# A change to a kernel

A Trainium2 kernel in raw Bass. Each change is traced through the code before it is run; then its result is given, and at the end why.

## The inputs

From the reference program:

~~~python
D_MODEL = 1024
BATCH = 1
SEQ = 256
DEPTH = 2
HEAD_DIM = 64
HEADS_PER_GROUP = 8
DILATION_GROUPS = ((128, 1), (512, 4), (2048, 16))
N_GROUPS = len(DILATION_GROUPS)
N_ATTN_HEADS = N_GROUPS * HEADS_PER_GROUP
QKV_WIDTH = N_ATTN_HEADS * HEAD_DIM
ATTN_OUT = HEADS_PER_GROUP * HEAD_DIM
CONV_WIDTH = D_MODEL
CONV_K = 3
D_FF = ((8 * D_MODEL // 3) + 127) // 128 * 128
IN_WIDTH = 3 * QKV_WIDTH + 3 * CONV_WIDTH + 2 * D_MODEL
NUM_BUCKETS = 32
MAX_DISTANCE = 2048
BLOCK = 128
N_SUB = 3
EPS = 1e-6
NEG_INF = -1e30
DEPTH_2 = 1
CHUNK = 64
N_HEADS = 16
N_KV_HEADS = 4
WINDOW = 128
WINDOW_CHUNKS = WINDOW // CHUNK
N_BUCKETS = 32
MAX_DISTANCE_2 = 128
LRU_WIDTH = D_MODEL
LRU_BLOCKS = 16
LRU_BLOCK = LRU_WIDTH // LRU_BLOCKS
CONV_WIDTH_2 = 4
LRU_C = 8.0
D_FF_2 = 2816
RMS_EPS = 1e-6
Q_W = N_HEADS * HEAD_DIM
KV_W = N_KV_HEADS * HEAD_DIM
IN_W = Q_W + 2 * KV_W + 2 * LRU_WIDTH
N_BRANCHES = 2
NEG_INF_2 = -1e30
_drawn_inputs = setup_inputs
def setup_inputs(seed=0):
    out = dict(first_inputs(seed))
    for name, value in second_inputs(seed + 1).items():
        if name != "x":
            out[name + "_2"] = value
    return out
def setup_inputs(seed=0):
    import zlib
    import numpy as np
    out = dict(_drawn_inputs(seed))
    spreads = {}
    factors = {'rg_a_b_2': 4.374, 'attn_sinks_2': 8.0, 'ffn2_post_g_2': 3.552}
    for name, (base, spread) in spreads.items():
        noise = np.random.default_rng([zlib.crc32(name.encode()), seed]).standard_normal(out[name].shape)
        drawn = base * np.exp(spread * noise) if base else spread * noise
        out[name] = __import__('jax').numpy.asarray(drawn.astype(out[name].dtype))
    for name, factor in factors.items():
        out[name] = (out[name] * factor).astype(out[name].dtype)
    return out
~~~

## The kernel

This version passes the check below. Parts that the changes do not touch are left out, as marked.

~~~python
import math
from contextlib import ExitStack
import concourse.bass as bass
from concourse import mybir
F32 = mybir.dt.float32
F32R = mybir.dt.float32r
ALU = mybir.AluOpType
ACT = mybir.ActivationFunctionType
AX = mybir.AxisListType.X
P = 128
T = 256
D = 1024
KC = D // P
FF = 2816
UC = 256
NG = FF // UC
DEPTH = 2
HD = 64
QKV = 1536
EPS = 1e-6
NEG = -1e30
ADA_UNITS = 3 * D // UC
STAGES = ("ffn", "mix1", "ffn", "ffn", "mix1", "ffn", "ffn", "mix2", "ffn")
UNITS = {"ffn": 3 * NG, "mix1": 48, "mix2": 34}
BASE = [sum(UNITS[k] for k in STAGES[:s]) for s in range(len(STAGES))]
NORMS = len(STAGES)
STEPS = 16
TAIL_AT1, TAIL_AT2 = 30, 14
V_ADA = 0
V_NORM = 72
V_C = 120
V_CONV = 200
V_FINAL = 248
V_G2 = 256
V_CONV2 = 304
V_CONVB2 = 336
V_BA = 344
V_BX = 352
V_LAM = 360
V_BG = 368
def up_unit(i, kh):
    return kh if i == 0 else 3 * i - 1 + kh
def down_unit(i):
    return 3 * i + 4 if i < NG - 1 else 3 * NG - 1
def is_up(s, k):
    return STAGES[s] == "ffn" and k not in [down_unit(i) for i in range(NG)]
def slot_tables():
    slot, prev, full, last = [], [], [], {}
    raws = [32, 32, 32]
    for s, kind in enumerate(STAGES):
        for k in range(UNITS[kind]):
            n = len(slot)
            if kind == "ffn" and k % 4 == 3 or kind != "ffn" and k == UNITS[kind] - 1:
                c = 3
            else:
                c = min(range(3), key=lambda q: last.get(q, -1))
            slot.append(c)
            prev.append(last.get(c, -1))
            last[c] = n
            raws[n % 3] += 32 if is_up(s, k) else 16
            full.append(raws[n % 3])
    return slot, prev, full
SLOT, PREV, RAW_FULL = slot_tables()
# ... lines 64 to 80 stand in the diff
    for s in range(NORMS):
        for t in range(2):
            ev += [("f", s, t)] if s == 5 else []
            ev += [("p", s, t)] if s >= 6 else []
            ev += [("n", s + 1, t)] if s < 8 else []
    return {e: i for i, e in enumerate(ev)}
STAT = stat_events()
def x_ready(s, t, h, final=False):
    c = 4 * s + (4 if s > 5 else 0)
    if s == 5:
        return c + 4 * t + (2 if final else 0) + h + 1
    return c + 2 * t + h + 1
def build(nc, a, out):
    ctx = ExitStack()
    with ctx:
        def sb(name, shape, dt=F32, where=None):
            return (where or ctx).enter_context(nc.sbuf_tensor(name, shape, dt))
        def sem(name):
            return ctx.enter_context(nc.semaphore(name))
        scr1 = nc.dram_tensor("bias_lines_1", (24, 384), F32, kind="Internal").ap()
        scr2 = nc.dram_tensor("bias_lines_2", (16, 384), F32, kind="Internal").ap()
        raw = sb("raw", [P, 4, 2048])
        hi = sb("hi", [P, 3, 2048], F32R)
        lo = sb("lo", [P, 3, 2048], F32R)
        x = sb("x", [P, 2, D])
        nh = sb("nh", [P, KC, T], F32R)
        nl = sb("nl", [P, KC, T], F32R)
        acc = sb("acc", [P, 3 * D])
        cH = sb("cH", [P, KC, T], F32R)
        cL = sb("cL", [P, KC, T], F32R)
        gate_b = sb("gate_b", [P, D])
        f1 = sb("f1", [P, 512])
        f2 = sb("f2", [P, 512])
        f3 = sb("f3", [P, 512])
        cpad = sb("cpad", [P, 2, T + 4])
        oH1 = sb("oH1", [P, 4, T], F32R)
        oL1 = sb("oL1", [P, 4, T], F32R)
        ident = sb("ident", [P, P])
        ones = sb("ones", [P, 1])
        vec = sb("vec", [P, 384])
        cs = sb("cs", [P, KC])
        cwl = sb("cwl", [P, 24])
        z8 = sb("z8", [P, KC])
        eps = sb("eps", [P, 2])
        spare = sb("spare", [P, 1])
        rstd = sb("rstd", [P, len(STAT)])
        negm = sb("negm", [P, 4, 2])
        ssum = sb("ssum", [P, 4, 2])
        rinv = sb("rinv", [P, 2])
        nsink = sb("nsink", [P, 16])
# ... lines 131 to 274 left out
                h = s // 2
                return [(q1, g * 4 + h // 2, (h % 2) * HD, k1, g * 4 + h // 2, g * 512 + h * HD)
                        for g in range(3)]
            hp = s // 2
            kv = hp // 2
            return [(q2, hp, e * HD, k2 if kv % 2 == e else k2s, kv // 2, kv * HD)
                    for e in range(2)]
        def width(s):
            return P if s % 2 == 0 else 2 * P
        def d_ready(eng, s, t, h):
            if (t, h) == (1, 1):
                eng.wait_ge(unit_done, BASE[s] + UNITS[STAGES[s]])
            else:
                eng.wait_ge(d_done, 3 * s + 2 * t + h + 1)
        block = ctx.enter_context(nc.Block())
        @block.sync
        def _(sp):
            def load(n, *srcs):
                if n >= 3:
                    sp.wait_ge(lo_done, n - 2)
                elif n == 1:
                    sp.wait_ge(ada_p, 3)
                else:
                    sp.wait_ge(ada_d, 3 + n // 2)
                dst = raw[:, n % 3, :].rearrange("p (k f) -> p k f", k=srcs[0].shape[1])
                w = srcs[0].shape[2]
                for g, src in enumerate(srcs):
                    sp.dma_start(dst[:, :, g * w:(g + 1) * w], src).then_inc(raw_full[n % 3], 16)
            def load_ada(unit):
                if unit is None:
                    return
                p, u = unit
                n = ada_no(p, u)
                if n:
                    sp.wait_ge(ada_used, n)
                else:
                    sp.wait_ge(ada_p, 4)
                sp.dma_start(raw[:, 3, :].rearrange("p (k f) -> p k f", k=KC),
                             ada_v[p // 3][:, :, (p % 3) * 3 * D + u * UC:(p % 3) * 3 * D + (u + 1) * UC])\
                    .then_inc(raw_full[3], 16)
            def ffn(s, g_v, u_v, d_v):
                b = BASE[s]
                mid, end = ffn_ada(s)
                def up(i, kh):
                    rows_, c = slice(4 * kh, 4 * kh + 4), slice(i * UC, (i + 1) * UC)
                    load(b + up_unit(i, kh), g_v[:, rows_, c], u_v[:, rows_, c])
                up(0, 0)
                up(0, 1)
                up(1, 0)
                up(1, 1)
                load(b + down_unit(0), d_v[0])
                for i in range(NG):
                    load_ada(mid[i])
                    if i + 2 < NG:
                        up(i + 2, 0)
                        up(i + 2, 1)
                    elif i + 2 == NG:
                        load(b + down_unit(NG - 1), d_v[NG - 1])
                    load_ada(end[i])
                    if i + 2 < NG:
                        load(b + down_unit(i + 1), d_v[i + 1])
            def tail(s, at, units, srcs, wo, ada):
                for n, (kind, j) in enumerate(units):
                    view, c0, w = srcs[kind]
                    load(BASE[s] + at + n, view[:, :, c0 + j * w:c0 + (j + 1) * w])
                    if ada and 2 <= n <= 12 and n % 2 == 0:
                        load_ada((ada, 5 + n // 2))
                for j in range(4):
                    load(BASE[s] + at + len(units) + j, wo[:, 2 * j:2 * j + 2, :])
            def mixer(s, l):
                b = BASE[s]
# ... lines 346 to 360 stand in the diff
                     {"ga": (win_v[l], 3 * QKV + 4 * D, UC), "ya": (wao_v[l], 0, 512),
                      "gc": (win_v[l], 3 * QKV + 3 * D, UC), "yc": (wco_v[l], 0, UC)}, wo_v[l], s + 1)
            for u in range(8):
                c = u % 4
                if u >= 4:
                    if c % 2:
                        sp.wait_ge(ada_p, c // 2 + 1)
                    else:
                        sp.wait_ge(ada_d, c // 2 + 1)
                sp.dma_start(raw[:, c, :].rearrange("p (k f) -> p k f", k=KC),
                             ada_v[0][:, :, u * UC:(u + 1) * UC]).then_inc(raw_full[c], 16)
            for l in range(DEPTH):
                ffn(3 * l, wg_v[2 * l], wu_v[2 * l], wd_v[2 * l])
                mixer(3 * l + 1, l)
                ffn(3 * l + 2, wg_v[2 * l + 1], wu_v[2 * l + 1], wd_v[2 * l + 1])
            ffn(6, *[v[0] for v in ffn2_v[0]])
            for n, c in enumerate([5, 0, 1, 2, 3, 4, 6, 10, 7, 11, 8, 12, 9, 13]):
                load(BASE[7] + n, win2_v[0][:, :, c * UC:(c + 1) * UC])
            tail(7, TAIL_AT2, TAIL2,
                 {"ga": (wgate2_v[0], D, UC), "ya": (wao2_v[0], 0, UC), "gc": (wgate2_v[0], 0, UC),
                  "yc": (wlru_v[0], 0, UC)}, wo2_v[0], None)
            ffn(8, *[v[0] for v in ffn2_v[1]])
            for t in range(2):
                for h in range(2):
                    sp.wait_ge(x_done, x_ready(8, t, h))
                    sp.dma_start(out[t * P:(t + 1) * P, h * 512:(h + 1) * 512], x[:, t, h * 512:(h + 1) * 512])\
                        .then_inc(out_full, 16)
            sp.wait_ge(out_full, 64)
        @block.gpsimd
        def _(gp):
            gp.memset(ident[:, :], 0.0).then_inc(const_done, 1)
            gp.memset(ones[:, :], 1.0).then_inc(const_done, 1)
            gp.memset(ones_w[:, :], 1.0).then_inc(ones_rdy, 1)
            gp.memset(eps[:, 0:1], EPS).then_inc(const_done, 1)
            gp.memset(eps[:, 1:2], 4 * EPS).then_inc(const_done, 1)
            gp.memset(z8[:, :], 0.0).then_inc(const_done, 1)
            gp.memset(cpad[:, :, 0:4], 0.0).then_inc(const_done, 1)
            gp.wait_ge(const_done, 6)
            gp.memset(relt1[32:33, :], 1.0).then_inc(const_done, 1)
            gp.wait_ge(const_done, 7)
            gp.affine_select(out=ident[:, :], in_=ident[:, :], compare_op=ALU.not_equal, fill=1.0,
                             base=0, pattern=[[-1, P]], channel_multiplier=1).then_inc(const_done, 1)
            def load_gate(s):
                if s:
                    gp.wait_ge(x_done, x_ready(s - 1, 1, 1))
                if s < 6:
                    l, sub = divmod(s, 3)
                    src = a["ada_b"][l:l + 1, sub * 3 * D + 2 * D:sub * 3 * D + 3 * D]
                else:
                    src = a[("ffn1_post_g_2", "mix_post_g_2", "ffn2_post_g_2")[s - 6]]
                gp.dma_start(gate_b[:, :], src.to_broadcast([P, D])).then_inc(gb_full, 16)
# ... lines 412 to 449 left out
        def _(act):
            A = nc.scalar.activation
            def split(n):
                act.wait_ge(raw_full[n % 3], RAW_FULL[n])
                if PREV[n] >= 0:
                    act.wait_ge(unit_done, PREV[n] + 1)
                A(parts_of(n)[0], raw[:, n % 3, :], ACT.Copy).then_inc(hi_done, 1)
# ... lines 457 to 500 left out
            def change(s, between, behind):
                Aq = s + 1
                for t in range(2):
                    if s == 5:
                        row_std(("f", s, t), half_of(t), lambda h: act.wait_ge(x_done, x_ready(s, t, h)), 1.0)
                    if s >= 6:
                        row_std(("p", s, t), lambda h: PC[:, t * D + h * 512:t * D + (h + 1) * 512],
                                lambda h: d_ready(act, s, t, h), 1.0 if s == 7 else 4.0)
                    if s < 8:
                        norm_x(Aq, t, lambda h: act.wait_ge(x_done, x_ready(s, t, h, True)))
                        if t == 0:
                            between()
                        apply(Aq, t)
                if s < 8:
                    behind()
            def ffn(s, fo):
                b = BASE[s]
                def silu(i, t):
                    if t:
                        after(b + up_unit(i, 1))
                    else:
                        act.wait_ge(gu0_done, fo * NG + i + 1)
                    A(sg[:, t, :], pair(i)[:, t * 512:t * 512 + UC], ACT.Silu).then_inc(sil_done, 1)
                def hidden(i):
                    act.wait_ge(hT_done, (fo * NG + i) * 2 + 2)
                    if i > 1:
                        after(b + down_unit(i - 2))
                    A(by_tile(hid(cH, i)), turned(i), ACT.Copy).then_inc(hH_done, 2)
                def hidden_tile(i, t):
                    act.wait_ge(hT_done, (fo * NG + i) * 2 + t + 1)
# ... lines 531 to 535 left out
                for i in range(1, NG):
                    split(b + 3 * i + 2)
                    hidden(i - 1)
                    if i < NG - 1:
# ... lines 540 to 545 left out
                silu(NG - 1, 0)
                silu(NG - 1, 1)
                A(spare[:, :], eps[:, 0:1], ACT.Sqrt)
                hidden_tile(NG - 1, 0)
                if s < 8:
                    split(b + 34)
                hidden_tile(NG - 1, 1)
# ... lines 553 to 576 left out
            def tail(s, at, units, banks, to_gate, gbias, mH, m32, n0, per_chunk):
                b = BASE[s] + at
                for n, (kind, j) in enumerate(units):
# ... lines 580 to 592 left out
                    elif kind == "yc":
# ... lines 594 to 598 left out
                split(b + len(units) + 3)
            def mixer_behind(s):
                def behind():
                    A(spare[:, :], eps[:, 0:1], ACT.Silu)
                    split(BASE[s] + 2)
                return behind
# ... lines 605 to 641 left out
            def mixer(s, l):
                b = BASE[s]
# ... lines 644 to 689 left out
            def wo_between(s):
                def between():
                    split(BASE[s + 1])
                    split(BASE[s + 1] + 1)
                return between
            def nothing():
                pass
            for l in range(DEPTH):
                s = 3 * l
                ffn(s, 2 * l)
                change(s, nothing, lambda: split(BASE[s + 1] + 2))
                mixer(s + 1, l)
                change(s + 1, wo_between(s + 1), mixer_behind(s + 2))
                ffn(s + 2, 2 * l + 1)
                change(s + 2, nothing, mixer_behind(s + 3))
            ffn(6, 4)
            change(6, nothing, lambda: split(BASE[7] + 2))
            b = BASE[7]
            for n in range(6):
# ... lines 709 to 711 left out
                elif n:
# ... lines 713 to 715 left out
            def lru(j, stage):
# ... lines 717 to 720 left out
                elif stage == 1:
# ... lines 722 to 763 left out
            change(7, wo_between(7), mixer_behind(8))
            ffn(8, 5)
            change(8, nothing, nothing)
        @block.vector
        def _(dve):
            V = nc.vector
            def split(n):
                dve.wait_ge(hi_done, n + 1)
                h, l = parts_of(n)
                V.tensor_tensor(l, raw[:, n % 3, :], h.bitcast(F32), ALU.subtract).then_inc(lo_done, 1)
# ... lines 774 to 784 left out
            def ada(unit):
                if unit is not None:
                    ada_unit(unit[1] * UC, 3, (ada_no(*unit) + 3) * 16, ada_used)
# ... lines 788 to 796 left out
            def gates_in(p):
                dve.wait_ge(gate_mm, p + 1)
                dve.wait_ge(gb_full, (p + 1) * 16)
                V.tensor_tensor(gate_b[:, 0:512], PB[:, 0:512], gate_b[:, 0:512], ALU.add)
                V.tensor_tensor(gate_b[:, 512:1024], PB[:, 512:1024], gate_b[:, 512:1024], ALU.add)\
                    .then_inc(gate_rdy, 1)
# ... lines 803 to 813 left out
                for h in range(2):
                    V.tensor_scalar(xn[:, h * 512:(h + 1) * 512], x[:, t, h * 512:(h + 1) * 512], rs, None, ALU.mult)\
                        .then_inc(xn_done, 1)
            def apply(Aq, t):
                ub = norm_tiles(Aq)[1]
                gain, shift = gains(Aq)
                dve.wait_ge(tn_done, 4 * Aq + 2 * t + 2)
                for c in range(4, KC):
                    src = PC[:, t * D + c * P:t * D + (c + 1) * P]
                    if shift is None:
                        i = V.tensor_scalar(ub[:, c, :], src, gain[:, c:c + 1], None, ALU.mult)
                    else:
                        i = V.tensor_scalar(ub[:, c, :], src, gain[:, c:c + 1], shift[:, c:c + 1], ALU.mult, ALU.add)
                    if c % 2:
                        i.then_inc(ud_done, 1)
                dve.drain()
                for j in range(4):
                    dve.wait_ge(nh_done, Aq * 8 + t * 4 + j + 1)
                    V.tensor_tensor(nl[:, 2 * j:2 * j + 2, t * P:(t + 1) * P], ub[:, 2 * j:2 * j + 2, :],
                                    nh[:, 2 * j:2 * j + 2, t * P:(t + 1) * P].bitcast(F32), ALU.subtract)\
                        .then_inc(nl_done, 1)
            def add_gated(s, t):
                for h in range(2):
                    xh = x[:, t, h * 512:(h + 1) * 512]
                    d_ready(dve, s, t, h)
                    dve.drain()
                    V.tensor_tensor(f1[:, :], PC[:, t * D + h * 512:t * D + (h + 1) * 512],
                                    gate_b[:, h * 512:(h + 1) * 512], ALU.mult)
                    dve.drain()
                    V.scalar_tensor_tensor(xh, f1[:, :], 1.0 if STAGES[s] == "mix1" else 0.5, xh,
                                           ALU.mult, ALU.add).then_inc(x_done, 1)
            def final_norm(t):
                rs = recip(("f", 5, t))
                if t == 0:
                    dve.wait_ge(fin_full, 16)
                for h in range(2):
                    xh = x[:, t, h * 512:(h + 1) * 512]
                    V.scalar_tensor_tensor(xh, xh, rs, final_b[:, h * 512:(h + 1) * 512], ALU.mult, ALU.mult)\
                        .then_inc(x_done, 1)
            def add_postnorm(s, t):
                rs = recip(("p", s, t))
                if t == 0:
                    dve.wait_ge(gb_full, (s + 1) * 16)
                for h in range(2):
                    xh = x[:, t, h * 512:(h + 1) * 512]
                    d_ready(dve, s, t, h)
                    dve.drain()
                    V.scalar_tensor_tensor(f1[:, :], PC[:, t * D + h * 512:t * D + (h + 1) * 512], rs,
# ... lines 862 to 868 stand in the diff
                        early()
                    if s < 6:
# ... lines 871 to 876 stand in the diff
                        normed(Aq, t)
                        if t == 0:
                            between()
                            if Aq < 6:
                                mods(Aq)
                        apply(Aq, t)
                if s < 8:
                    behind()
            def ffn(s, fo, first=None):
                b = BASE[s]
                mid, end = ffn_ada(s)
                def mult(i, t):
                    dve.wait_ge(sil_done, (fo * NG + i) * 2 + t + 1)
                    V.tensor_tensor(hs[:, t, :], pair(i)[:, t * 512 + UC:(t + 1) * 512], sg[:, t, :], ALU.mult)\
                        .then_inc(h32_done, 1)
                def low(i):
                    dve.wait_ge(hH_done, (fo * NG + i) * 2 + 2)
                    V.tensor_tensor(by_tile(hid(cL, i)), turned(i), by_tile(hid(cH, i)).bitcast(F32), ALU.subtract)\
                        .then_inc(hL_done, 2)
                def low_tile(i, t):
                    dve.wait_ge(hH_done, (fo * NG + i) * 2 + t + 1)
                    V.tensor_tensor(by_tile(hid(cL, i))[:, t], turned(i)[:, t], by_tile(hid(cH, i))[:, t].bitcast(F32),
                                    ALU.subtract).then_inc(hL_done, 1)
                split(b + 3)
                if first is not None:
                    first()
# ... lines 903 to 914 stand in the diff
                        gates_in(s)
                    split(b + 3 * i + 4)
                    ada(end[i])
                split(b + 32)
                low(NG - 2)
                if s < 8:
                    split(b + 33)
                mult(NG - 1, 0)
                mult(NG - 1, 1)
                low_tile(NG - 1, 0)
                return lambda: low_tile(NG - 1, 1)
            def tick(blk, st0, s0, k, buse, n=4):
                if k < n:
                    s = s0 + k
                    pr, w = len(parts(blk, s)), width(s)
                    h = s // 2
                    dve.wait_ge(sc_done, st0 + s + 1)
                    if s % 2 == 0:
                        dve.wait_ge(b_full[h % 2], (buse + h // 2 + 1) * 16)
                    if s >= 2:
                        dve.wait_ge(t_done, st0 + s - 1)
                    L = S[:, s % 2, 0:pr * w].rearrange("p (g n) -> p g n", g=pr)
                    b = B[:, h % 2, 0:pr * 256].rearrange("p (g n) -> p g n", g=pr)
                    if blk == 2 and s % 2 == 0:
                        V.memset(b[0:64, :, 0:64], NEG)
                        V.memset(b[64:128, :, 192:256], NEG)
                        dve.drain()
                    sc = SC[:, 0:pr * w].rearrange("p (g n) -> p g n", g=pr) if blk == 1 \
                        else SC.rearrange("p (g n) -> p g n", g=2)[:, :, 0:w]
                    V.tensor_tensor(L, sc,
                                    b[:, :, ::-1] if w == 256 else b[:, :, 127::-1], ALU.add)
                    dve.drain()
                    if blk == 1:
                        V.reduce_max(negm[:, s % 4, 0:1], S[:, s % 2, 0:pr * w], AX, negate=True)\
                            .then_inc(lg_done, 1)
                    else:
                        V.reduce_max(negm[:, s % 4, :], L, AX, negate=True)
                        dve.drain()
                        V.tensor_tensor(negm[:, s % 4, :], negm[:, s % 4, :], nsink[:, 2 * h:2 * h + 2], ALU.min)
                        dve.drain()
                        V.tensor_tensor(sgap[:, s % 4, :], negm[:, s % 4, :], nsink[:, 2 * h:2 * h + 2],
                                        ALU.subtract).then_inc(lg_done, 1)
                if 2 <= k:
                    s = s0 + k - 2
                    dve.wait_ge(av_done, st0 + s + 1)
                    if s >= 1:
                        dve.wait_ge(o_done, st0 + s)
                    if blk == 1:
                        V.reciprocal(rinv[:, 0:1], ssum[:, s % 4, 0:1])
                        dve.drain()
                        h, t = s // 2, s % 2
                        V.tensor_scalar(otok[:, (h // 2) % 2, t, (h % 2) * HD:(h % 2 + 1) * HD],
                                        OB[:, (s % 2) * P:(s % 2) * P + HD], rinv[:, 0:1], None, ALU.mult)\
                            .then_inc(o_done, 1)
# ... lines 969 to 983 left out
            def tail(s, at, units, banks, to_gate, mH, mL, m32, ya, wide, n0, sg0, per_chunk, ada_):
                sgn = sg0
                b = BASE[s] + at
                for n, (kind, j) in enumerate(units):
                    if ada_ is not None and n <= 10 and n % 2 == 0:
                        ada((ada_, 6 + n // 2))
# ... lines 990 to 994 left out
                    elif kind == "ya":
# ... lines 996 to 1005 left out
                        dve.drain()
                        e = (j % 2) if wide else 0
                        V.tensor_tensor(m32[:, :], m32[:, :], ya[:, e * 512:(e + 1) * 512], ALU.add)\
                            .then_inc(m32_done, 1)
                        dve.wait_ge(mH_done, n0 + j + 1)
                        V.tensor_tensor(mL[:, 2 * j:2 * j + 2, :].rearrange("p c t -> p (c t)"), m32[:, :],
                                        mH[:, 2 * j:2 * j + 2, :].rearrange("p c t -> p (c t)").bitcast(F32),
                                        ALU.subtract).then_inc(mL_done, 1)
                        dve.wait_ge(mL_done, n0 + j + 1)
                    split(b + n + 3)
                split(b + len(units) + 3)
            dve.wait_ge(rowsT, 1)
            V.tensor_copy(vec[:, :], PA[:, 0:384]).then_inc(vec_done, 1)
            dve.wait_ge(cs_done, 1)
            for u in range(0, 8, 2):
                ada_unit(u * UC, u % 4, (u // 4 + 1) * 16, ada_d)
                if u == 0:
                    normed(0, 0)
            dve.wait_ge(lines_mm, 1)
            V.tensor_copy(lines[0:8, 0, :], PA[0:8, 512:896])
            V.tensor_copy(lines[0:8, 1, :], PB[0:8, 0:384])
            V.tensor_copy(lines[0:8, 2, :], PC[0:8, 1536:1920])
            V.tensor_copy(lines[0:16, 3, :], PA[0:16, 0:384])
            dve.drain().then_inc(lines_sb, 1)
            mods(0)
            apply(0, 0)
            split(0)
            normed(0, 1)
            split(1)
            apply(0, 1)
            split(2)
            def small_terms():
                dve.wait_ge(lam_a, 4)
                dve.wait_ge(sink_full, 16)
                V.tensor_scalar(lamk[:, 4, :], lamk[:, 1, :], 1.0, None, ALU.add)
                V.tensor_scalar(nsink[:, :], nsink[:, :], -1.0, None, ALU.mult)
                dve.drain()
                V.tensor_scalar(lamk[:, 5, :], lamk[:, 4, :], -1.0, None, ALU.add)
                dve.drain()
                V.tensor_tensor(lamk[:, 5, :], lamk[:, 1, :], lamk[:, 5, :], ALU.subtract)
                V.reciprocal(lamk[:, 0, :], lamk[:, 4, :])
                dve.drain()
                V.tensor_tensor(lamk[:, 5, :], lamk[:, 5, :], lamk[:, 0, :], ALU.mult)
                V.tensor_tensor(lamk[:, 2, :], lamk[:, 2, :], lamk[:, 3, :], ALU.add)
                dve.drain()
                V.tensor_tensor(lamk[:, 2, :], lamk[:, 2, :], lamk[:, 5, :], ALU.add)
                dve.drain()
                V.tensor_scalar(lamk[:, 0, :], lamk[:, 2, :], -8.0, None, ALU.mult)
                dve.drain()
            def mixer(s, l):
                b = BASE[s]
# ... lines 1057 to 1062 stand in the diff
                    split(b + 9 + 2 * r)
                    split(b + 10 + 2 * r)
                    ada((s + 1, r))
                st0 = l * STEPS
                def conv(j, taps):
                    for tap in taps:
                        if tap == 0:
                            for m in range(2):
                                V.tensor_scalar(f3[:, m * T:(m + 1) * T], cpad[:, m, 2:2 + T],
                                                cwl[:, 2 * j + m:2 * j + m + 1], None, ALU.mult)
                            continue
                        dve.drain()
                        for m in range(2):
                            V.scalar_tensor_tensor(f3[:, m * T:(m + 1) * T], cpad[:, m, 2 + tap:2 + tap + T],
                                                   cwl[:, tap * 8 + 2 * j + m:tap * 8 + 2 * j + m + 1],
                                                   f3[:, m * T:(m + 1) * T], ALU.mult, ALU.add)
                    if taps[-1] == 2:
                        dve.drain()
                        V.tensor_tensor(f3[:, :], f3[:, :], f1[:, :], ALU.mult).then_inc(c32_done, 1)
                def conv_low(j):
                    dve.wait_ge(cH_done, l * 4 + j + 1)
                    V.tensor_tensor(cL[:, 2 * j:2 * j + 2, :].rearrange("p c t -> p (c t)"), f3[:, :],
                                    cH[:, 2 * j:2 * j + 2, :].rearrange("p c t -> p (c t)").bitcast(F32),
                                    ALU.subtract)
                def last_chunk():
                    chunk_T(l * 4 + 3, 3, oH1, oL1)
                    conv(3, (0, 1, 2))
                    conv_low(3)
                for j in range(4):
                    c = b + 18 + 3 * j
                    if j:
                        chunk_T(l * 4 + j - 1, j - 1, oH1, oL1)
                    tick(1, st0, 4 * j, 0, l * 4)
                    if j:
                        conv(j - 1, (0, 1))
                    tick(1, st0, 4 * j, 1, l * 4)
                    if j:
                        conv(j - 1, (2,))
                        conv_low(j - 1)
                    tick(1, st0, 4 * j, 2, l * 4)
                    split(c + 3)
                    tick(1, st0, 4 * j, 3, l * 4)
                    split(c + 4)
                    tick(1, st0, 4 * j, 4, l * 4)
                    after(c + 2)
                    dve.wait_ge(cv_act, (l * 4 + j + 1) * 2)
                    V.tensor_tensor(cpad[:, :, 4:], prod[2].rearrange("p (c t) -> p c t", c=2),
                                    f2[:, :].rearrange("p (c t) -> p c t", c=2), ALU.mult)
                    tick(1, st0, 4 * j, 5, l * 4)
                    split(c + 5)
                gates = {0: f1, 1: f2, 2: f1, 3: f2}
                tail(s, TAIL_AT1, TAIL1, BANK1, lambda kind, j: gates[j] if kind == "ga" else f3,
                     mH1, mL1, m321, ya1, True, l * 4, l * 8, last_chunk, s + 1)
            def nothing():
# ... lines 1117 to 1138 stand in the diff
                mixer(s + 1, l)
                wo_change(s + 1, lambda: split(BASE[s + 2] + 2))
                ffn_change(s + 2, ffn(s + 2, 2 * l + 1), lambda: split(BASE[s + 3] + 2))
            ffn_change(6, ffn(6, 4), lambda: split(BASE[7] + 2))
            b = BASE[7]
            for n in range(6):
                if n == 0:
                    after(b)
                    V.tensor_copy(v2[:, :, :], prod[0].rearrange("p (t f) -> p t f", t=2))
                if n == 5:
                    dve.wait_ge(cv_act, 4 * 2 * 2 + 1)
                    V.tensor_copy(k2s[0:64, :, :], k2[64:128, :, :])
                    V.tensor_copy(k2s[64:128, :, :], k2[0:64, :, :])
                split(b + n + 3)
            def lru(j, stage):
                if stage == 0:
                    dve.wait_ge(lru_a, 3 * j + 1)
                    for m in range(2):
                        i = V.tensor_scalar(lw[:, m * T:(m + 1) * T], ra[:, m * T:(m + 1) * T],
                                            lamk[:, 0, 2 * j + m:2 * j + m + 1], None, ALU.mult)
                    i.then_inc(lru_v, 1)
                    V.tensor_tensor(ig, ig, xc, ALU.mult).then_inc(lru_v, 1)
                elif stage == 1:
                    dve.wait_ge(lru_a, 3 * j + 2)
                    V.tensor_tensor(lw, ra, ra, ALU.mult)
                    dve.drain()
                    V.scalar_tensor_tensor(lw, lw, 1.0, lt, ALU.add, ALU.mult).then_inc(lru_v, 1)
                else:
                    dve.wait_ge(lru_a, 3 * j + 3)
                    V.tensor_tensor(lt, lt, ig, ALU.mult).then_inc(lru_v, 1)
                    dve.drain()
                    for m in range(2):
                        V.tensor_tensor_scan(lw[:, m * T:(m + 1) * T], ra[:, m * T:(m + 1) * T],
                                             lt[:, m * T:(m + 1) * T], 0.0, ALU.mult, ALU.add)
                    dve.drain()
                    dve.wait_ge(gl_done, j + 1)
                    V.tensor_tensor(lw, lw, gl, ALU.mult).then_inc(lru_v, 1)
                    dve.wait_ge(cH_done, 8 + j + 1)
                    V.tensor_tensor(cL[:, 2 * j:2 * j + 2, :].rearrange("p c t -> p (c t)"), lw,
                                    cH[:, 2 * j:2 * j + 2, :].rearrange("p c t -> p (c t)").bitcast(F32),
                                    ALU.subtract).then_inc(lru_v, 1)
            def conv2(j):
                V.tensor_copy(cpad[:, :, 4:], prod[0].rearrange("p (c t) -> p c t", c=2))
                dve.drain()
                for m in range(2):
                    c = 2 * j + m
                    V.tensor_scalar(xc[:, m * T:(m + 1) * T], cpad[:, m, 1:1 + T],
                                    vec[:, V_CONV2 + c:V_CONV2 + c + 1], vec[:, V_CONVB2 + c:V_CONVB2 + c + 1],
# ... lines 1187 to 1219 left out
            wo_change(7, lambda: split(BASE[8] + 2))
            ffn_change(8, ffn(8, 5), nothing)
        @block.tensor
        def _(pe):
# ... lines 1224 to 1250 left out
            def wide(n, o, kh, t, first, last, Aq=None, mid=None):
                arrive(n)
                for e in range(2):
# ... lines 1254 to 1259 left out
                    if e == 0 and mid is not None:
                        mid()
# ... lines 1262 to 1286 left out
            def ffn(s, fo):
                b = BASE[s]
                def up(i, kh, t, Aq=None, mid=None):
                    n = b + up_unit(i, kh)
                    m = wide(n, pair(i)[:, t * 512:(t + 1) * 512], kh, t, kh == 0, kh == 1, Aq, mid)
                    if t:
                        m.then_inc(unit_done, 1)
                    elif kh:
                        m.then_inc(gu0_done, 1)
                def turn_h(i, t):
                    pe.wait_ge(h32_done, (fo * NG + i) * 2 + t + 1)
# ... lines 1298 to 1300 left out
                def down(i, t, h):
                    n = b + down_unit(i)
                    arrive(n)
                    pe.wait_ge(hL_done, (fo * NG + i) * 2 + (t + 1 if i == NG - 1 else 2))
                    for f in range(2):
                        m = tok3(PC[:, t * D + h * 512:t * D + (h + 1) * 512], n, f * D + h * 512, 512,
                                 tile_of(hid(cH, i), f, t), tile_of(hid(cL, i), f, t), i == 0 and f == 0, i == NG - 1 and f == 1)
                    if (t, h) == (1, 1):
                        m.then_inc(unit_done, 1)
                    elif i == NG - 1:
                        m.then_inc(d_done, 1)
                up(0, 0, 0, s)
                up(0, 1, 0, s, lambda: turn_x(s, 1))
                up(0, 0, 1, s)
                up(0, 1, 1, s)
                for i in range(1, NG):
                    if i == 7 and s < 6:
                        pe.wait_ge(gate_rdy, s + 1)
                    up(i, 0, 0)
                    up(i, 0, 1)
                    turn_h(i - 1, 0)
                    turn_h(i - 1, 1)
                    up(i, 1, 0)
                    up(i, 1, 1)
                    if i < NG - 1:
                        if i == 6 and s < 6:
                            pe.wait_ge(hL_done, (fo * NG + i - 1) * 2 + 2)
# ... lines 1328 to 1331 left out
                i = NG - 1
# ... lines 1333 to 1347 left out
            def tick(blk, st0, s0, k, v, taken=None, n=4):
                if k < n:
# ... lines 1350 to 1353 left out
                    for g, (qt, qc, p0, kt, kc, _) in enumerate(parts(blk, s)):
                        c0 = g * w if blk == 1 else g * 512
                        i = MM(SC[:, c0:c0 + w], qt[p0:p0 + HD, qc, (s % 2) * P:(s % 2 + 1) * P],
                               kt[p0:p0 + HD, kc, 0:w], start=True, stop=True, skip_group_check=True)
# ... lines 1358 to 1391 left out
            def tail(s, at, units, banks, oH, oL, wide_, first_unit, nka, taken):
                for n, (kind, j) in enumerate(units):
                    k = BASE[s] + at + n
                    if n == 0:
                        first_unit(k, banks[n])
                    elif kind in ("ga", "gc"):
                        unit(k, banks[n], nh, nl)
                    elif kind == "ya":
# ... lines 1400 to 1403 left out
            def out_proj(s, mH, mL, n0):
                b = BASE[s] + UNITS[STAGES[s]] - 4
# ... lines 1406 to 1452 left out
            def mixer(s, l):
                b = BASE[s]
                def value(n, t, Aq=None, mid=None):
                    m = wide(b + n, pair(1 - n // 2 % 2)[:, t * 512:(t + 1) * 512], n % 2, t, n % 2 == 0, n % 2 == 1,
                             Aq, mid)
# ... lines 1458 to 1499 left out
            b = BASE[7]
# ... lines 1501 to 1585 left out
~~~

## The check

Each version is built for the chip and then run in the instruction-level simulator with its race detector on. The run must end, and the outputs must be finite and agree with the reference within bounds. A version can fail by a data race, a semaphore race, a deadlock, NaN or inf, wrong values, a read of memory that it has not written, or a refusal by the build. The simulator fills memory that was never written with NaN and refuses most reads of bytes that still belong to an earlier tile.

## Change 1, to the kernel above

~~~diff
--- before.py
+++ after.py
@@ -64,17 +64,14 @@
 def ada_no(p, u):
     return u - 8 if p == 0 else 4 + (p - 1) * ADA_UNITS + u
 def ffn_ada(s):
-    if s == 0:
-        units, twice = [(0, u) for u in range(8, 12)] + [(1, u) for u in range(12)], (1, 2, 3, 4, 5, 6)
-    elif s in (2, 3):
-        units, twice = [(s + 1, u) for u in range(12)], (3, 6)
-    else:
-        return [None] * NG, [None] * NG
+    units = [(0, u) for u in range(8, 12)] if s == 0 else []
+    if s in (0, 2, 3):
+        units += [(s + 1, u) for u in range(12 if s == 2 else 8)]
     units = iter(units)
     mid, end = [None] * NG, [None] * NG
-    for i in range(NG - 1):
-        mid[i] = next(units) if i in twice else None
-        end[i] = next(units)
+    for i in range(1, NG - 1):
+        mid[i] = next(units, None)
+        end[i] = next(units, None) if s != 3 and i in (4, 6, 8) else None
     return mid, end
 def stat_events():
     ev = [("n", 0, t) for t in range(2)]
@@ -346,15 +343,16 @@
                 for n in range(6):
                     e = n % 2
                     load(b + n, win_v[l][:, 4 * e:4 * e + 4, 2 * QKV + n // 2 * 512:2 * QKV + (n // 2 + 1) * 512])
-                load_ada((s + 1, 0))
+                    if n >= 2:
+                        load_ada((s, 6 + n))
                 for n in range(12):
                     c = n % 2 * QKV + n // 2 * UC
                     if n >= 6 and n % 2 == 0:
-                        load_ada((s + 1, n // 2 - 2))
+                        load_ada((s + 1, n // 2 - 3))
                     load(b + 6 + n, win_v[l][:, :, c:c + UC])
                 for n in range(12):
-                    if n in (0, 2):
-                        load_ada((s + 1, 4 + n // 2))
+                    if n in (0, 2, 4):
+                        load_ada((s + 1, 3 + n // 2))
                     c = 3 * QKV + n % 3 * D + n // 3 * UC
                     load(b + 18 + n, win_v[l][:, :, c:c + UC])
                 tail(s, TAIL_AT1, TAIL1,
@@ -862,7 +860,7 @@
                                            gate_b[:, h * 512:(h + 1) * 512], ALU.mult, ALU.mult)
                     dve.drain()
                     V.tensor_tensor(xh, xh, f1[:, :], ALU.add).then_inc(x_done, 1)
-            def change(s, early, between, behind):
+            def change(s, early, midway, between, behind):
                 Aq = s + 1
                 for t in range(2):
                     if t == 0:
@@ -871,6 +869,8 @@
                         add_gated(s, t)
                     else:
                         add_postnorm(s, t)
+                    if t == 0:
+                        midway()
                     if s == 5:
                         final_norm(t)
                     if s < 8:
@@ -903,12 +903,11 @@
                 mult(0, 0)
                 mult(0, 1)
                 split(b + 4)
-                ada(end[0])
                 for i in range(1, NG - 1):
+                    ada(mid[i])
                     split(b + 3 * i + 2)
                     low(i - 1)
                     split(b + 3 * i + 3)
-                    ada(mid[i])
                     mult(i, 0)
                     mult(i, 1)
                     if i == 6 and s < 6:
@@ -1057,6 +1056,8 @@
                 V.tensor_copy(cwl[:, :], vec[:, l * 24 + V_CONV:l * 24 + V_CONV + 24])
                 for n in range(6):
                     split(b + n + 3)
+                    if n >= 2:
+                        ada((s, 6 + n))
                 for r in range(6):
                     if r == 3:
                         gates_in(s)
@@ -1117,22 +1118,19 @@
                 pass
             def ffn_change(s, late, behind):
                 if s < 6:
-                    def between():
-                        late()
-                        split(BASE[s + 1] + 1)
-                    change(s, nothing, between, behind)
+                    change(s, nothing, late, lambda: split(BASE[s + 1] + 1), behind)
                 elif s < 8:
                     def early():
+                        split(BASE[s + 1] + 1)
                         late()
-                        split(BASE[s + 1] + 1)
-                    change(s, early, nothing, behind)
+                    change(s, early, nothing, nothing, behind)
                 else:
-                    change(s, late, nothing, nothing)
+                    change(s, late, nothing, nothing, nothing)
             def wo_change(s, behind):
                 def between():
                     split(BASE[s + 1])
                     split(BASE[s + 1] + 1)
-                change(s, nothing, between, behind)
+                change(s, nothing, nothing, between, behind)
             for l in range(DEPTH):
                 s = 3 * l
                 ffn_change(s, ffn(s, 2 * l, small_terms if l == 0 else None), lambda: split(BASE[s + 1] + 2))
~~~

### Trace

1. The hunks, in order.
 - `ffn_ada`: changes which ada units each ffn stage takes, and at which `mid[i]`/`end[i]`. It touches `raw[:, 3]`, `raw_full[3]`, `ada_used` and `acc`.
 - Sync `mixer`: `load_ada((s, 6 + n))` for n = 2..5; the `(s + 1, ...)` loads shift by one.
 - DVE `change`: new `midway` callback after the t = 0 addition to x.
 - DVE `ffn`: `ada(end[0])` removed, `ada(mid[i])` moved to the top of iteration i.
 - DVE `mixer`: `ada((s, 6 + n))` after `split(b + n + 3)` for n = 2..5.
 - `ffn_change`/`wo_change`: `late` becomes `midway` for s < 6; for s = 6, 7 `split(BASE[s + 1] + 1)` precedes `late`.

2. Unit lists. `ADA_UNITS` = 12.
 - For s = 0 the list is (0,8..11) then (1,0..7), 12 units. The loop i = 1..9 gives 9 mids, and ends at 4, 6 and 8 give 3, so all 12 are placed.
 - For s = 2 it is (3,0..11), also 12. For s = 3 it is (4,0..7), 8 units on mid[1..8], and mid[9] is None.
 - Other stages have an empty list and `next(units, None)` gives None.
 - Mixer 1 then adds (1,8..11) and (2,0..5), with (2,6..11) in the tail. Mixer 4 does the same with 4 and 5.
 - By `ada_no` the sequence is 0..3, 4..11, 12..15, 16..27, 28..39 and so on, without gap or repeat. DVE and sync name the same units in the same order.

3. Do the ffn loads meet their consumers in s = 0?
 - Sync issues units 0..4 up front, then in i = 0 loads 5, 6 and 7. `load(7)` waits lo_done >= 5, that is splits 0..4. Then in i = 1 comes `load_ada((0, 8))` with n = 0, waiting `ada_p` 4.
 - DVE has done splits 0..4 before `ada(mid[1])`, which waits `raw_full[3]` >= 48. The startup gave slot 3 two loads (u = 3, 7), 32, and this one makes 48. It closes.
 - Middle trip, i = 4: before `load_ada(mid[4])` sync has issued load(16), needing splits 0..13. DVE has split 3*3+4 = 13 before `ada(mid[4])`. For `end[4]`, sync has issued load 18, needing splits 0..15; DVE has reached split 16.
 - Last trip, i = 9: load(31) needs splits 0..28, and DVE has reached 3*8+4 = 28. It closes.

4. Is the pass 0 gate ready for `gates_in(0)` at i = 6? Units (0,8..11) are consumed at mid[1..4], before i = 6. The matmul that raises `gate_mm` is in left-out lines. On the DVE side the order is sound.

5. Does `midway` break the change for s < 6? `late` is `low_tile(NG - 1, 1)`, which waits `hH_done`. ACT issues `hidden_tile(NG - 1, 1)` inside its ffn, before its `change`. The DVE instruction now precedes `normed(Aq, 0)` and used to follow it. Before it only `add_gated(s, 0)` runs, whose `d_ready` needs the t = 0 down products, and those wait `hL_done` of t + 1 = 1 tile of the last group, given by `low_tile(NG - 1, 0)`. No new circular wait is visible.

6. For s = 6, 7 the early order is split(b+34), then `late` (only s = 6 is an ffn). ACT's printed order is `hidden_tile(NG - 1, 0)`, `split(b + 34)`, `hidden_tile(NG - 1, 1)`, so DVE now follows ACT's order. It closes.

7. Mixer 1, b = BASE[1] = 33. The state on entry: `ada_used` has one increment per unit consumed in ffn 0, 12 in all. That each `ada_unit` gives one increment lies in left-out lines, but `load_ada` waits exactly `ada_used >= n` to free the single slot `raw[:, 3]`, which protects it only if unit n-1 brings the count to n.

8. Sync side, by hand:
 - n = 0, 1: load(33), load(34).
 - n = 2: load(35); `load_ada((1, 8))`, `ada_no` = 4 + 0 + 8 = 12, wait ada_used >= 12, met.
 - n = 3: load(36); `load_ada((1, 9))`, number 13, wait ada_used >= 13.
 - n = 4: load(37), after that wait in sync's program order.
 - n = 5: load(38).

9. DVE side, by hand. Splits 33 and 34 happen in or before `change(0)`, and 35 in `behind`. Then the mixer:
 - n = 0: split(36).
 - n = 1: split(37).
 - n = 2: split(38), then `ada((1, 8))`, the instruction that lifts `ada_used` to 13.

10. Can DVE reach `ada((1, 8))` while sync sits at number 13?
 - `split(37)` does `dve.wait_ge(hi_done, n + 1)`, 38. ACT raises that in its split(37), after `act.wait_ge(raw_full[n % 3], RAW_FULL[n])`, on index 37 % 3 = 1.
 - `RAW_FULL` counts all increments up to unit 37's own, so only load(37) completes it. `raw_full[1]` has no other later producer, as ada loads go to `raw_full[3]`.
 - load(37) stands behind sync's wait for 13. So sync waits for DVE's `ada((1, 8))`, DVE waits for ACT's split(37), ACT waits for load(37), and load(37) waits for sync. The cycle is closed.

11. Might the cycle be a miscount of the prefetch distance? The untouched tail is a test.
 - There sync issues `load_ada` of (ada,6) at n = 2 and of (ada,7) after load(at+4). DVE consumes (ada,6) at the top of n = 0, having split only up to at+2. All those loads precede the second ada wait.
 - The later 12-unit loop: (2,0) is issued before load(b+12), and `ada((2, 0))` follows split(b+10). (2,1) is issued before load(b+14), after b+13 is out. Those are fine.
 - In the new block the consumer comes after split(b+5), while the next ada wait comes right after load(b+3), two loads too early. The distance does not fit, on any timing.

12. Remaining places. Mixer 4 has the same layout with numbers ada_no(4,8) = 48 and 49, and would stick too, but is never reached. The tensor engine's waits on `ada_used` for the scale and shift of pass 1 are left out; if one asked for all twelve units it would also hang, earlier and in the same class. Slot `raw[:, 3]` has no race, since every load waits for the previous use.

13. Weighing. Unit lists, ffn placement and `midway` trace clean. The cycle in mixer 1 among sync, DVE and ACT is certain on every schedule and comes before any output. The forecast is a deadlock in the first mixer, at the load of ada unit (1,9).

Verdict before the run: it deadlocks (chance of passing: 3 in 100).

### Result

The version deadlocked.

~~~text
DeadlockException: Deadlock detected!
simulate(): machine quiescent with 43 timeline(s) still parked — deadlock:
  core 0 I-1017: parked on SemWait { wait: SyncWait { sync_type: semaphore, id: 137, ant_name: Some("lg_done"), wait_mode: sem_ge_imm, wait_value: Some(2), wait_reg: None }, receive_overhead_ns: 8 }
  core 0 I-1398: parked on SemWait { wait: SyncWait { sync_type: semaphore, id: 101, ant_name: Some("raw_full1"), wait_mode: sem_ge_imm, wait_value: Some(256), wait_reg: None }, receive_overhead_ns: 4 }
  core 0 I-187: parked on SemWait { wait: SyncWait { sync_type: semaphore, id: 106, ant_name: Some("ada_used"), wait_mode: sem_ge_imm, wait_value: Some(13), wait_reg: None }, receive_overhead_ns: 0 }
  core 0 I-4174: parked on SemWait { wait: SyncWait { sync_type: semaphore, id: 107, ant_name: Some("hi_done"), wait_mode: sem_ge_imm, wait_value: Some(38), wait_reg: None }, receive_overhead_ns: 7 }
  core 0 I-8779: parked on SemWait { wait: SyncWait { sync_type: semaphore, id: 108, ant_name: Some("lo_done"), wait_mode: sem_ge_imm, wait_value: Some(38), wait_reg: None }, receive_overhead_ns: 29 }
[cut]
~~~

## Trying a fix

Step 10 found it. Sync holds at `ada_used` 13, the vector engine at `hi_done` 38, the activation engine at `raw_full1` 256. Loads (s, 9) to (s, 11) must follow load(b + 5), load(b + 6), load(b + 7); this also cures mixer 4. The message is cut.

~~~diff
--- before.py
+++ after.py
@@ -344,8 +344,10 @@
                     e = n % 2
                     load(b + n, win_v[l][:, 4 * e:4 * e + 4, 2 * QKV + n // 2 * 512:2 * QKV + (n // 2 + 1) * 512])
-                    if n >= 2:
-                        load_ada((s, 6 + n))
+                    if n == 2:
+                        load_ada((s, 8))
                 for n in range(12):
                     c = n % 2 * QKV + n // 2 * UC
+                    if n < 3:
+                        load_ada((s, 9 + n))
                     if n >= 6 and n % 2 == 0:
                         load_ada((s + 1, n // 2 - 3))
~~~

Ada loads 9, 10 and 11 now wait for uses that follow splits b + 5, b + 6 and b + 7, whose weight loads are already out. They also precede load(b + 9), the first to need split b + 6, so neither queue waits in a circle. Order and counts stay the same. The remaining risk is the left-out gate matmul: a wait there for all twelve units before value unit b + 5 would hang, and a missing wait would race. Chance of passing: 77 in 100.

The patched version passed the check.

The run confirms the new places of the ada loads in both mixers: it ended within bounds, so the guessed danger in the left-out gate matmul's waits did not show. The patched version was not run on a chip. The patch cures the fault. It gives up a little of the change's early loading: units (s, 9) to (s, 11) are each issued two weight loads later. All twelve units and the vector engine's places stay.

## Why change 1 failed

Each engine's waits run in program order, so a wait for the reuse of a single slot must stand behind every load of the same queue that the slot's previous consumer needs; the rule comes from the code. Before the change one ada load followed all six value loads and the next stood only before load(b + 12), while the first use followed split(b + 10). The same waits would stop a chip; not run there.

The trace in hindsight. The forecast was right, by the right cause. Steps 8 to 10 decided it. Step 10 has one false phrase, "no other later producer": load(40) and load(43) also increment `raw_full[1]`, but they too are behind sync's wait, so the cycle stands. Step 12's mixer 4 cycle (numbers 48 and 49) was never reached in the failing run; the patched version lacks it, as both mixers share the repaired code. Steps 4, 7 and 12 touched left-out lines; the message's wait for 13, one above the twelve units used in ffn 0, fits step 7's one increment per unit. Step 12's possible tensor-engine hang did not show in the patched run.

To carry over. When loads into a single-slot buffer are interleaved with a prefetch stream on one in-order queue, check for each slot-reuse wait that every stream load needed before the previous unit's consumer has already been issued.
